# Pacing of the key transposes for the second half of the prompt inside the mLSTM chunk loop

A Trainium2 kernel in Tile, reviewed for correctness before it was run.

## The reference

~~~python
import jax, jax.numpy as jnp
from jax import lax
import numpy as np
D_MODEL = 1024
BATCH = 1
SEQ = 1024
DEPTH = 1
DEC_BATCH = 8
DEC_SEQ = 4
PAST_LEN = 8192
PAGE_SIZE = 128
GM_WIDTH = D_MODEL
GM_GROUPS = 4
GM_CHUNK = 128
ML_HEADS = 4
ML_HEAD_DIM = D_MODEL // ML_HEADS
ML_WIDTH = ML_HEADS * ML_HEAD_DIM
ML_CHUNK = 64
CONV_W = 4
D_FF = -(-8 * D_MODEL // (3 * 256)) * 256
EPS = 1e-6
IN_SPLITS = (GM_WIDTH, GM_WIDTH, ML_WIDTH, ML_WIDTH, ML_WIDTH, ML_WIDTH, ML_HEADS, ML_HEADS, D_MODEL, D_MODEL)
IN_COLS = sum(IN_SPLITS)
kernel_name = "gated_gmlp_mlstm_hybrid_step"
def rmsnorm(x, g):
    xf = x.astype(jnp.float32)
    y = xf * lax.rsqrt(jnp.mean(xf * xf, axis=-1, keepdims=True) + EPS)
    return y.astype(x.dtype) * g
def layernorm(x, g, b):
    xf = x.astype(jnp.float32)
    mu = jnp.mean(xf, axis=-1, keepdims=True)
    var = jnp.mean(jnp.square(xf - mu), axis=-1, keepdims=True)
    return ((xf - mu) * lax.rsqrt(var + EPS)).astype(x.dtype) * g + b
def head_norm(h, g):
    mu = jnp.mean(h, axis=-1, keepdims=True)
    var = jnp.mean(jnp.square(h - mu), axis=-1, keepdims=True)
    return (h - mu) * lax.rsqrt(var + EPS) * g.reshape(ML_HEADS, ML_HEAD_DIM).astype(jnp.float32)
def gmlp_spatial(u, v, w_s, b_s, L):
    B, T, W = v.shape
    n_chunks = T // L
    ws = jnp.tril(w_s[:, :L, :L])
    vb = v.reshape(B, n_chunks, L, GM_GROUPS, W // GM_GROUPS)
    s = jnp.einsum('gts,bnsgc->bntgc', ws, vb) + b_s[:, :L].T[None, None, :, :, None]
    return u * s.reshape(B, T, W)
def causal_conv(xp, w, b, T):
    out = b
    for j in range(CONV_W):
        out = out + w[j] * xp[:, j:j + T]
    return out
def mlstm_chunkwise(q, k, v, i_pre, logf, C0, n0, m0, L):
    B, T, H, DH = q.shape
    N = T // L
    to_chunks = lambda a: a.reshape(B, N, L, H, DH).transpose(1, 0, 3, 2, 4)
    gate_chunks = lambda a: a.reshape(B, N, L, H).transpose(1, 0, 3, 2)
    mask = jnp.tril(jnp.ones((L, L), dtype=bool))
    def step(carry, inp):
        C, n, m = carry
        qc, kc, vc, ic, fc = inp
        bcum = jnp.cumsum(fc, axis=-1)
        dmat = bcum[..., :, None] - bcum[..., None, :] + ic[..., None, :]
        dmat = jnp.where(mask, dmat, -jnp.inf)
        inter = bcum + m[..., None]
        m_t = jnp.maximum(inter, jnp.max(dmat, axis=-1))
        w_inter = jnp.exp(inter - m_t)
        s = jnp.exp(dmat - m_t[..., None]) * jnp.einsum('bhtd,bhsd->bhts', qc, kc)
        num = w_inter[..., None] * jnp.einsum('bhvd,bhtd->bhtv', C, qc) + jnp.einsum('bhts,bhsv->bhtv', s, vc)
        den = w_inter * jnp.einsum('bhd,bhtd->bht', n, qc) + jnp.sum(s, axis=-1)
        h = num / jnp.maximum(jnp.abs(den), jnp.exp(-m_t))[..., None]
        b_last = bcum[..., -1]
        tail = b_last[..., None] - bcum + ic
        m_new = jnp.maximum(b_last + m, jnp.max(tail, axis=-1))
        decay = jnp.exp(b_last + m - m_new)
        w_in = jnp.exp(tail - m_new[..., None])
        C_new = decay[..., None, None] * C + jnp.einsum('bhs,bhsv,bhsd->bhvd', w_in, vc, kc)
        n_new = decay[..., None] * n + jnp.einsum('bhs,bhsd->bhd', w_in, kc)
        return (C_new, n_new, m_new), h
    (C, n, m), h = lax.scan(step, (C0, n0, m0),
                            (to_chunks(q), to_chunks(k), to_chunks(v), gate_chunks(i_pre), gate_chunks(logf)))
    h = h.transpose(1, 0, 3, 2, 4).reshape(B, T, H, DH)
    return h, C, n, m
def hybrid_layer(x, conv_state, C0, n0, m0, gm_chunk, ml_chunk,
                 g_norm1, w_in, b_i, b_f, ln_g, ln_b, w_s, b_s, conv_w, conv_b, hn_g,
                 b_gate, w_proj_a, w_proj_b, w_out, g_norm2, w_ffn_in, w_ffn_out):
    B, T, _ = x.shape
    h = rmsnorm(x, g_norm1)
    z = h @ w_in
    bounds = np.cumsum(IN_SPLITS)[:-1].tolist()
    u_gm, v_gm, q_raw, k_raw, v_ml, o_ml, i_raw, f_raw, ga, gb = jnp.split(z, bounds, axis=-1)
    u = jax.nn.gelu(u_gm, approximate=False)
    v_n = layernorm(jax.nn.gelu(v_gm, approximate=False), ln_g, ln_b)
    a_out = gmlp_spatial(u, v_n, w_s, b_s, gm_chunk)
    qk_raw = jnp.concatenate([q_raw, k_raw], axis=-1)
    qk_pad = jnp.concatenate([conv_state.astype(qk_raw.dtype), qk_raw], axis=1)
    conv_new = qk_pad[:, -(CONV_W - 1):]
    qk = jax.nn.silu(causal_conv(qk_pad, conv_w, conv_b, T))
    q = qk[..., :ML_WIDTH].reshape(B, T, ML_HEADS, ML_HEAD_DIM).astype(jnp.float32)
    k = (qk[..., ML_WIDTH:].reshape(B, T, ML_HEADS, ML_HEAD_DIM).astype(jnp.float32)
         * (ML_HEAD_DIM ** -0.5))
    vm = v_ml.reshape(B, T, ML_HEADS, ML_HEAD_DIM).astype(jnp.float32)
    i_pre = (i_raw + b_i).astype(jnp.float32)
    logf = jax.nn.log_sigmoid((f_raw + b_f).astype(jnp.float32))
    hm, C, n, m = mlstm_chunkwise(q, k, vm, i_pre, logf,
                                  C0.astype(jnp.float32), n0.astype(jnp.float32), m0.astype(jnp.float32),
                                  ml_chunk)
    hm = head_norm(hm, hn_g).reshape(B, T, ML_WIDTH).astype(x.dtype)
    b_out = jax.nn.sigmoid(o_ml) * hm
    merged = (jax.nn.sigmoid(ga + b_gate[0]) * (a_out @ w_proj_a)
              + jax.nn.sigmoid(gb + b_gate[1]) * (b_out @ w_proj_b))
    x = x + merged @ w_out
    h2 = rmsnorm(x, g_norm2)
    gt, up = jnp.split(h2 @ w_ffn_in, 2, axis=-1)
    x = x + (jax.nn.silu(gt) * up) @ w_ffn_out
    return x, v_n, conv_new, C, n, m
def setup_inputs(seed: int = 0) -> dict:
    key = jax.random.key(seed)
    ks = jax.random.split(key, 32)
    nrm = lambda k, shape, s: jax.random.normal(k, shape, jnp.float32) * s
    f32 = jnp.float32
    inputs = {
        "x_prompt": nrm(ks[0], (BATCH, SEQ, D_MODEL), 1.0),
        "x_sample": nrm(ks[1], (DEC_BATCH, DEC_SEQ, D_MODEL), 1.0),
        "state_conv": nrm(ks[2], (DEPTH, DEC_BATCH, CONV_W - 1, 2 * ML_WIDTH), 1.0),
        "state_C": nrm(ks[3], (DEPTH, DEC_BATCH, ML_HEADS, ML_HEAD_DIM, ML_HEAD_DIM), ML_HEAD_DIM ** -0.5),
        "state_n": nrm(ks[4], (DEPTH, DEC_BATCH, ML_HEADS, ML_HEAD_DIM), 0.5),
        "state_m": nrm(ks[5], (DEPTH, DEC_BATCH, ML_HEADS), 1.0),
        "g_norm1": 1.0 + nrm(ks[6], (DEPTH, D_MODEL), 0.02),
        "w_in": nrm(ks[7], (DEPTH, D_MODEL, IN_COLS), D_MODEL ** -0.5),
        "b_i": nrm(ks[8], (DEPTH, ML_HEADS), 0.1),
        "b_f": jnp.linspace(3.0, 6.0, ML_HEADS, dtype=f32)[None, :] + nrm(ks[9], (DEPTH, ML_HEADS), 0.1),
        "ln_g": 1.0 + nrm(ks[10], (DEPTH, GM_WIDTH), 0.02),
        "ln_b": nrm(ks[11], (DEPTH, GM_WIDTH), 0.02),
        "w_s": nrm(ks[12], (DEPTH, GM_GROUPS, GM_CHUNK, GM_CHUNK), GM_CHUNK ** -0.5),
        "b_s": 1.0 + nrm(ks[13], (DEPTH, GM_GROUPS, GM_CHUNK), 0.02),
        "conv_w": nrm(ks[14], (DEPTH, CONV_W, 2 * ML_WIDTH), CONV_W ** -0.5),
        "conv_b": nrm(ks[15], (DEPTH, 2 * ML_WIDTH), 0.02),
        "hn_g": 1.0 + nrm(ks[16], (DEPTH, ML_WIDTH), 0.02),
        "b_gate": nrm(ks[17], (DEPTH, 2, D_MODEL), 0.02),
        "w_proj_a": nrm(ks[18], (DEPTH, GM_WIDTH, D_MODEL), GM_WIDTH ** -0.5),
        "w_proj_b": nrm(ks[19], (DEPTH, ML_WIDTH, D_MODEL), ML_WIDTH ** -0.5),
        "w_out": nrm(ks[20], (DEPTH, D_MODEL, D_MODEL), D_MODEL ** -0.5),
        "g_norm2": 1.0 + nrm(ks[21], (DEPTH, D_MODEL), 0.02),
        "w_ffn_in": nrm(ks[22], (DEPTH, D_MODEL, 2 * D_FF), D_MODEL ** -0.5),
        "w_ffn_out": nrm(ks[23], (DEPTH, D_FF, D_MODEL), D_FF ** -0.5),
        "g_final": 1.0 + nrm(ks[24], (D_MODEL,), 0.02),
    }
    return inputs
def reference(x_prompt, x_sample, state_conv, state_C, state_n, state_m,
              g_norm1, w_in, b_i, b_f, ln_g, ln_b, w_s, b_s, conv_w, conv_b, hn_g,
              b_gate, w_proj_a, w_proj_b, w_out, g_norm2, w_ffn_in, w_ffn_out, g_final):
    Bp, Tp, _ = x_prompt.shape
    Ts = x_sample.shape[1]
    xp, xs = x_prompt, x_sample
    conv_p, C_p, n_p, m_p = [], [], [], []
    conv_s, C_s, n_s, m_s, v_s = [], [], [], [], []
    for l in range(DEPTH):
        w = (g_norm1[l], w_in[l], b_i[l], b_f[l], ln_g[l], ln_b[l], w_s[l], b_s[l], conv_w[l], conv_b[l],
             hn_g[l], b_gate[l], w_proj_a[l], w_proj_b[l], w_out[l], g_norm2[l], w_ffn_in[l], w_ffn_out[l])
        zc = jnp.zeros((Bp, CONV_W - 1, 2 * ML_WIDTH), xp.dtype)
        zC = jnp.zeros((Bp, ML_HEADS, ML_HEAD_DIM, ML_HEAD_DIM), jnp.float32)
        zn = jnp.zeros((Bp, ML_HEADS, ML_HEAD_DIM), jnp.float32)
        zm = jnp.zeros((Bp, ML_HEADS), jnp.float32)
        xp, _, cp, Cp, np_, mp = hybrid_layer(xp, zc, zC, zn, zm, GM_CHUNK, min(ML_CHUNK, Tp), *w)
        xs, vgs, cs, Cs, ns, ms = hybrid_layer(xs, state_conv[l], state_C[l], state_n[l], state_m[l],
                                               Ts, Ts, *w)
        conv_p.append(cp); C_p.append(Cp.astype(state_C.dtype)); n_p.append(np_.astype(state_n.dtype))
        m_p.append(mp.astype(state_m.dtype))
        conv_s.append(cs); C_s.append(Cs.astype(state_C.dtype)); n_s.append(ns.astype(state_n.dtype))
        m_s.append(ms.astype(state_m.dtype)); v_s.append(vgs)
    y_prompt = rmsnorm(xp, g_final)
    y_sample = rmsnorm(xs, g_final)
    return (y_prompt, y_sample,
            jnp.stack(conv_p), jnp.stack(C_p), jnp.stack(n_p), jnp.stack(m_p),
            jnp.stack(conv_s), jnp.stack(C_s), jnp.stack(n_s), jnp.stack(m_s), jnp.stack(v_s))
_first_inputs = setup_inputs
def setup_inputs(seed=0):
    import zlib
    import numpy as np
    out = dict(_first_inputs(seed))
    spreads = {}
    factors = {'ln_g': 2.91,
     'ln_b': 2.83,
     'b_s': 7.238,
     'hn_g': 8.0,
     'b_gate': 8.0,
     'g_norm2': 3.985,
     'g_final': 2.852}
    for name, (base, spread) in spreads.items():
        noise = np.random.default_rng([zlib.crc32(name.encode()), seed]).standard_normal(out[name].shape)
        drawn = base * np.exp(spread * noise) if base else spread * noise
        out[name] = __import__('jax').numpy.asarray(drawn.astype(out[name].dtype))
    for name, factor in factors.items():
        out[name] = (out[name] * factor).astype(out[name].dtype)
    return out
_narrow_inputs = setup_inputs
def setup_inputs(seed=0):
    out = dict(_narrow_inputs(seed))
    wider = {'ln_g': 3.27, 'ln_b': 3.27, 'b_s': 3.2, 'hn_g': 3.58, 'g_final': 3.2}
    for name, times in wider.items():
        mean = out[name].mean()
        out[name] = (mean + times * (out[name] - mean)).astype(out[name].dtype)
    return out
_drawn_inputs = setup_inputs
def setup_inputs(seed=0):
    import zlib
    import numpy as np
    out = dict(_drawn_inputs(seed))
    spreads = {}
    factors = {}
    for name, (base, spread) in spreads.items():
        noise = np.random.default_rng([zlib.crc32(name.encode()), seed]).standard_normal(out[name].shape)
        drawn = base * np.exp(spread * noise) if base else spread * noise
        out[name] = __import__('jax').numpy.asarray(drawn.astype(out[name].dtype))
    for name, factor in factors.items():
        out[name] = (out[name] * factor).astype(out[name].dtype)
    return out
~~~

## The kernel before

This version read memory that it had not written, or went out of bounds:

~~~text
RuntimeError: Attempt to read data for sbuf tensor kt_1769 (id: 195) accessed memory that's potentially conflicting with
  - raw_qk_1415 (line 63, id: 168)
~~~

Parts that the change does not touch are left out, as marked.

~~~python
from collections import deque
from contextlib import ExitStack, nullcontext
import concourse.bass as bass
import concourse.tile as tile
from concourse import mybir
from concourse._compat import with_exitstack
from concourse.masks import make_identity
F32 = mybir.dt.float32
F32R = mybir.dt.float32r
AF = mybir.ActivationFunctionType
ALU = mybir.AluOpType
P = 128
D = 1024
TP = 1024
TS = 32
T = TP + TS
KT = D // P
H = 4
DH = 256
CW = 352
NB = 8
LT = 4
DFF = 2816
NF = DFF // P
EPS = 1e-6
NEG = -3.0e38
NWARM = 23
NCST = 4
FCH = ((0, 512), (512, 256), (768, 288))
REDO = (6, 7)
SLOTS = 34
NSTD = 1
NFT = 5
HT = T // 2
HC = HT // 2
SLOT_W = 1088
COL = dict(u=0, vg=8, q=16, k=24, v=32, o=40, ga=48, gb=56)
# ... lines 38 to 46 left out
):
    nc = tc.nc
    PE, V, A, G, SP = nc.tensor, nc.vector, nc.scalar, nc.gpsimd, nc.sync
    sp = ctx.enter_context(tc.tile_pool(name="slots", bufs=SLOTS))
    wp = ctx.enter_context(tc.tile_pool(name="wp", bufs=2))
    cp = ctx.enter_context(tc.tile_pool(name="cp", bufs=1))
    mp = ctx.enter_context(tc.tile_pool(name="mp", bufs=2))
    scoped = ctx.enter_context(ExitStack())
    lp = scoped.enter_context(tc.tile_pool(name="lp", bufs=2))
    fp = None
    pm = ctx.enter_context(tc.tile_pool(name="pm", bufs=2, space=bass.MemoryType.PSUM))
    banks = ctx.enter_context(ExitStack())
    pa = banks.enter_context(tc.tile_pool(name="pa", bufs=2, space=bass.MemoryType.PSUM))
    pw = None
    dp = ctx.enter_context(tc.tile_pool(name="dp", bufs=1, space=bass.MemoryType.DRAM))
    def S(name, dt=F32):
        return sp.tile([P, SLOT_W], dt, tag="s", name=name)
    def bank(name):
        return pm.tile([P, 512], F32, tag="sm", name=name)
    def f(ap):
        return ap.bitcast(F32)
    sig_d = [dp.tile([KT, P, T], F32, name=f"sig{i}_d") for i in range(2)]
    a_d = dp.tile([KT, P, T], F32, name="a_d")
    b_d = dp.tile([KT, P, T], F32, name="b_d")
    x2_d = dp.tile([KT, P, T], F32, name="x2_d")
    act_d = dp.tile([NF, P, T], F32, name="act_d")
    pm_d = dp.tile([KT, P, T], F32, name="pm_d")
    nm_d = dp.tile([36, P], F32, name="nm_d")
    wi_d = dp.tile([36, P], F32, name="wi_d")
    dec_d = dp.tile([64], F32, name="dec_d")
    qs_d = dp.tile([H, TS, DH], F32, name="qs_d")
    rs_d = dp.tile([9, P], F32, name="rs_d")
    idn = cp.tile([P, P], F32, name="idn")
    vec = cp.tile([P, 40], F32, name="vec")
    vall = lp.tile([P, 472], F32, bufs=1, name="vall")
    gbias, cvw, scT = vall[:, 0:8].unsqueeze(1), vall[:, 8:88], vall[:, 88:472]
    r01 = cp.tile([P, 2], F32, name="r01")
    gat = lp.tile([P, 9, 8], F32, bufs=1, name="gat")
    cols = lp.tile([P, 4, 36], F32, bufs=1, name="cols")
    decB = lp.tile([P, 64], F32, bufs=1, name="decB")
    decS = cp.tile([NB, H], F32, name="decS")
    maskneg = lp.tile([P, P], F32, bufs=1, name="maskneg")
    masks_s = cp.tile([TS, TS], F32, name="masks_s")
    bsel = cp.tile([TS, TS], F32, name="bsel")
    bm4 = cp.tile([P, NB], F32, name="bm4")
    ncol = cp.tile([P, 8], F32, name="ncol")
    wsS = cp.tile([TS, 4, TS], F32, name="wsS")
    ones = cp.tile([P, 1], F32, name="ones")
# ... lines 95 to 116 left out
    def rstd_cols(ss, n, name, scale=1.0 / D):
        w = ss.shape[1]
        v = mp.tile([P, 9], F32, tag="rs_v", name=name + "_v")
        V.tensor_scalar(v[:n, :w], ss, scale, EPS, op0=ALU.mult, op1=ALU.add)
        return rsqrt_cols(v[:n, :w], n, w, name)
    def rsqrt_cols(v, n, w, name):
        s = mp.tile([P, 9], F32, tag="rs_s", name=name + "_s")
        A.activation(s[:n, :w], v, AF.Sqrt)
        r = mp.tile([P, 9], F32, tag="rs_r", name=name + "_r")
        V.reciprocal(r[:n, :w], s[:n, :w])
        t = mp.tile([P, 9], F32, tag="rs_t", name=name + "_t")
# ... lines 128 to 133 left out
    class TJob(Job):
# ... lines 135 to 138 left out
        def prep(self, i, raw):
            kt = self.kt
            self.wh = wp.tile([P, KT, P], F32R, tag="wh", name="wh")
            self.wl = wp.tile([P, KT, P], F32R, tag="wl", name="wl")
            A.activation(self.wh[:, :kt], raw[:, :kt], AF.Copy)
            V.tensor_tensor(self.wl[:, :kt], raw[:, :kt], f(self.wh[:, :kt]), op=ALU.subtract)
        def run(self):
            acc = pa.tile([P, 3, 512], F32, tag="acc", name="acc")
# ... lines 147 to 171 left out
    def fold(o, n):
        r = mp.tile([TS, 264], F32, tag="fold", bufs=1, name="fold")
# ... lines 174 to 176 left out
    class AJob(Job):
# ... lines 178 to 201 left out
        def run(self):
            n = self.n
            for g in range(3):
                acc = pa.tile([P, 3, 512], F32, tag="acc", name="acc_a")
# ... lines 206 to 217 left out
    class VStart(Job):
# ... lines 219 to 224 left out
        def run(self):
            vs = [new_v(h) for h in range(2)]
            accs = {}
            for t, q in [(t, q) for t in range(9) for q in range(2)]:
# ... lines 229 to 231 left out
                if q == 0:
                    accs[t] = pa.tile([P, 3, 512], F32, tag="acc", name="acc_v")
# ... lines 234 to 258 left out
    def load_to(n):
        while state["loaded"] < min(n, len(parts)):
            i = state["loaded"]
            src, job, _ = parts[i]
            raw = wp.tile([P, KT, P], F32, tag="wh" if i == 3 else "raw", bufs=2 if i == 3 else 3, name="raw")
# ... lines 264 to 289 left out
    def setup_consts():
        V.memset(ones, 1.0)
        warm = mp.tile([P, 1], F32, tag="ss", name="warm")
# ... lines 293 to 317 left out
    def load_x(t):
        n = P if t < 8 else TS
        xt[t] = wp.tile([P, D], F32, tag="wl", name=f"x{t}")
# ... lines 321 to 326 left out
    def norm_x(grp):
        w = len(grp)
        cols_n = sum(P if t < 8 else TS for t in grp)
        ss = mp.tile([P, 2], F32, tag="ss", name="ss")
        if grp[-1] == 8:
            V.memset(ss, 1.0)
        for i, t in enumerate(grp):
            n = P if t < 8 else TS
            sq = lp.tile([P, D], mybir.dt.bfloat16, tag="cst", bufs=NCST, name="sq")
# ... lines 336 to 338 left out
    def spread(grp, r):
        rb = bank("rb_ps")
        for i, t in enumerate(grp):
            n = P if t < 8 else TS
            rw = lp.tile([P, P], F32, tag="sT", name="rw")
# ... lines 344 to 381 left out
    def conv_evac(kind, h, dt, dst):
        ct = 8 * kind + 2 * h + dt
        def ev(acc):
# ... lines 385 to 399 left out
            co = lp.tile([P, 27], F32, tag="co", name="co")
# ... lines 401 to 403 left out
            cs = lp.tile([P, TS], F32, tag="cs", bufs=5, name="cs")
# ... lines 405 to 422 left out
    def gates():
        bc = [P, 9, 4]
        W = 36
# ... lines 426 to 435 left out
        V.reciprocal(z, z)
        V.tensor_tensor(z, e, z, op=ALU.mult)
        V.tensor_tensor(z2, z, z, op=ALU.mult)
        V.tensor_scalar(acc, z2, 1.0 / 17, None, op0=ALU.mult)
        for c in (15, 13, 11, 9, 7, 5, 3):
            V.scalar_tensor_tensor(acc, acc, 1.0 / c, z2, op0=ALU.add, op1=ALU.mult)
        V.scalar_tensor_tensor(acc, acc, 1.0, z, op0=ALU.add, op1=ALU.mult)
        V.tensor_scalar(fp, fp, 0.0, None, op0=ALU.min)
        V.scalar_tensor_tensor(lg[:, 0, :], acc, -2.0, fp, op0=ALU.mult, op1=ALU.add)
        yield
        yield
        ps = bank("g_ps")
        tr(ps[:W, 0:P], lg[:, 0, :])
        tr(ps[:W, P:2 * P], lg[:, 1, :])
        Ra, Rb = S("rowsA"), S("rowsB")
        def row(R, i):
            return R[:, i * P:(i + 1) * P]
        b_, g_, a_, Min, M, ML, R0, RA = (row(Ra, i) for i in range(8))
        t0, t1, t2, nM, wi, dcy = (row(Rb, i) for i in range(6))
        V.memset(R0[:W], 1.0)
        V.memset(RA[:W], 0.0)
        V.memset(R0[32:W].rearrange("p (b t) -> p b t", t=LT)[:, 0:NB, 0:1], 0.0)
        V.memset(RA[32:W].rearrange("p (b t) -> p b t", t=LT)[:, 0:NB, 0:1], NEG)
        V.tensor_tensor_scan(b_[:W], R0[:W], ps[:W, 0:P], 0.0, op0=ALU.mult, op1=ALU.add)
        V.memset(b_[32:W, TS:], 0.0)
        V.tensor_tensor(g_[:W], ps[:W, P:2 * P], b_[:W], op=ALU.subtract)
        V.tensor_tensor_scan(a_[:W], RA[:W], g_[:W], NEG, op0=ALU.add, op1=ALU.max)
        yield
        yield
        ps = bank("gm_ps")
        tr(ps[0:1, 0:32], a_[:32, P - 1:P])
        tr(ps[0:1, 32:64], b_[:32, P - 1:P])
        ab = mp.tile([1, 64], F32, tag="ab", bufs=1, name="ab")
        mrow = mp.tile([1, W], F32, tag="mrow", bufs=1, name="mrow")
        V.memset(mrow[:, 0:4], 0.0)
        V.tensor_copy(ab, ps[0:1, 0:64])
        aL = ab[:, 0:32].rearrange("p (j h) -> p j h", h=4)
        bL = ab[:, 32:64].rearrange("p (j h) -> p j h", h=4)
        mo = mrow[:, 4:36].rearrange("p (j h) -> p j h", h=4)
        for h in range(H):
            V.tensor_tensor_scan(mo[:, :, h], aL[:, :, h], bL[:, :, h], 0.0, op0=ALU.max, op1=ALU.add)
        SP.dma_start(m_prompt, mrow[:, 32:36])
        yield
        yield
        ps = bank("gi_ps")
        tr(ps[:32, 0:1], mrow[:, 0:32])
        V.tensor_copy(Min[:32], ps[:32, 0:1].to_broadcast([32, P]))
        V.memset(Min[32:W], 0.0)
        stm = mp.tile([W, NB, 1], F32, tag="stm", bufs=1, name="stm")
        SP.dma_start(stm[32:W, :, 0], state_m)
        def grp(r):
            return r[32:W, 0:TS].rearrange("p (b t) -> p b t", t=LT)
        V.tensor_copy(grp(Min), stm[32:W].to_broadcast([4, NB, LT]))
        V.tensor_tensor(M[:W], a_[:W], Min[:W], op=ALU.max)
        V.tensor_copy(ML[:32], M[:32, P - 1:P].to_broadcast([32, P]))
        V.tensor_copy(ML[32:W], M[32:W])
        V.tensor_copy(grp(ML), grp(M)[:, :, LT - 1:LT].to_broadcast([4, NB, LT]))
        V.tensor_tensor(t0[:W], g_[:W], ML[:W], op=ALU.subtract)
        V.tensor_tensor(t1[:W], b_[:W], M[:W], op=ALU.add)
        SP.dma_start(m_sample, grp(t1)[:, :, LT - 1], allow_slow_non_contiguous=True)
        V.tensor_tensor(t2[:W], Min[:W], M[:W], op=ALU.subtract)
        V.tensor_scalar(nM[:W], M[:W], -1.0, None, op0=ALU.mult)
        V.tensor_tensor(dcy[:W], Min[:W], ML[:W], op=ALU.subtract)
        A.activation(wi[:W], t2[:W], AF.Exp)
        A.activation(dcy[:W], dcy[:W], AF.Exp)
        SP.dma_start(nm_d, nM[:W])
        SP.dma_start(wi_d, wi[:W])
        SP.dma_start(dec_d[0:32].unsqueeze(1), dcy[:32, 0:1], allow_slow_non_contiguous=True)
        SP.dma_start(dec_d[32:64].rearrange("(h b) -> h b", b=NB), grp(dcy)[:, :, 0],
                     allow_slow_non_contiguous=True)
        SP.dma_start(decB, dec_d.unsqueeze(0).to_broadcast([P, 64]))
        SP.dma_start(decS, dec_d[32:64].rearrange("(h b) -> b h", b=NB), allow_slow_non_contiguous=True)
        yield
        yield
        ps = bank("gc_ps")
        for i, r in enumerate((g_, t0, t1, t2)):
            tr(ps[:, W * i:W * (i + 1)], r[:W])
        c2 = cols.rearrange("p a n -> p (a n)")
        V.tensor_copy(c2[:, 0:W], ps[:, 0:W])
        A.activation(c2[:, W:2 * W], ps[:, W:2 * W], AF.Exp)
        V.tensor_scalar(c2[:, W:2 * W], c2[:, W:2 * W], 0.0625, None, op0=ALU.mult)
        A.activation(c2[:, 2 * W:3 * W], ps[:, 2 * W:3 * W], AF.Exp, scale=-1.0)
        A.activation(c2[:, 3 * W:4 * W], ps[:, 3 * W:4 * W], AF.Exp)
        yield
    def colv(i, j, h, n=P):
        return cols[:n, i, 4 * j + h:4 * j + h + 1]
    lead = {}
    def kt_block(kt, k, g, i):
        dt, a, b = i // 16, i // 4 % 4, i % 4
        x = k[dt][32 * a:32 * a + 32, 512 * g:512 * (g + 1)].rearrange("p (j t) -> p j t", t=P)
        V.transpose(out=kt[32 * b:32 * b + 32, :, dt, 32 * a:32 * a + 32],
                    in_=x[:, :, 32 * b:32 * b + 32])
    def new_kt():
        return S("kt")[:, :D].rearrange("p (j a c) -> p j a c", a=2, c=P)
    def mlstm_lead(h, k):
        E, wb, kt = S("E"), S("wb"), new_kt()
        lead[h] = (E, wb, kt)
        for dst, src in ((E, nm_d), (wb, wi_d)):
            SP.dma_start(dst[:, :TP].rearrange("p (j t) -> p j t", t=P),
                         src[0:32].rearrange("(j h) t -> h j t", h=H)[h:h + 1].to_broadcast([P, 8, P]))
            SP.dma_start(dst[:, TP:T], src[32 + h:33 + h, 0:TS].to_broadcast([P, TS]))
        yield
        for n in range(6):
            for i in range(16 * n // 6, 16 * (n + 1) // 6):
                kt_block(kt, k, 0, i)
            yield
        E3 = E[:, :TP].rearrange("p (j t) -> p j t", t=P)
        V.tensor_tensor(E3, E3, maskneg.unsqueeze(1).to_broadcast([P, 8, P]), op=ALU.add)
        V.tensor_tensor(E[:TS, TP:T], E[:TS, TP:T], masks_s, op=ALU.add)
        for j in range(8):
            A.activation(E3[:, j], E3[:, j], AF.Exp, bias=colv(0, j, h))
        A.activation(E[:TS, TP:T], E[:TS, TP:T], AF.Exp, bias=colv(0, 8, h, TS))
        yield
        for n in range(6):
            for i in range(16 + 16 * n // 6, 16 + 16 * (n + 1) // 6):
                kt_block(kt, k, 0, i)
            yield
    def mlstm(h, q, k, so):
        E, wb, kt0 = lead.pop(h)
        E3 = E[:, :TP].rearrange("p (j t) -> p j t", t=P)
        vs = vtiles.pop(h)
        def vt(j):
            return vs[j // 3][:, j % 3]
        cst = {}
        def load_c(b):
            c = lp.tile([P, 2, DH], F32, tag="cst", bufs=NCST, name="cst")
            SP.dma_start(c, state_C[0, b, h].rearrange("(v p) d -> p v d", p=P))
            cst[b] = c
        qk = {}
        Cx = [None, None, None]
        kts, vsp = {0: kt0}, []
        def split(hi, lo, x, eng=V):
            A.activation(hi, x, AF.Copy)
            return eng.tensor_tensor(lo, x, f(hi), op=ALU.subtract).ins
        def mm3(o, l, r, start, stop):
            mm(o, l[0], r[0], start, False)
            mm(o, l[0], r[1], False, False)
            mm(o, l[1], r[0], False, stop)
        def s1(j):
            js = slice(P * j, P * (j + 1))
            b = bank("s_ps")
            for dt in range(2):
                mm(b[:, 0:P], k[dt][:, js], q[dt][:, js], dt == 0, dt == 1)
            sT = lp.tile([P, 2, P], F32R, tag="sT", name="sT")
            V.scalar_tensor_tensor(E3[:, j], b[:, 0:P], 0.0625, E3[:, j], op0=ALU.mult, op1=ALU.mult)
            after = [split(sT[:, 0], sT[:, 1], E3[:, j])]
            kt = kts[j // 4][:, j % 4].rearrange("p a c -> p (a c)")
            kw = lp.tile([P, 2, DH], F32R, tag="cst", bufs=NCST, name="kw")
            A.activation(kw[:, 0], kt, AF.Copy, scale=colv(1, j, h))
            after.append(V.scalar_tensor_tensor(kw[:, 1], kt, colv(1, j, h), f(kw[:, 0]),
                                                op0=ALU.mult, op1=ALU.subtract).ins)
            if j == 0:
                vsp.append(S("vsp", F32R)[:, :1032].rearrange("p (b i n) -> p b i n", b=2, n=258))
            v2 = [vsp[0][:, j % 2, i] for i in range(2)]
            split(*v2, vt(j)[:, 0:258])
            qw = None
            if j > 0:
                qw = lp.tile([P, 2, 2 * P], F32R, tag="cst", bufs=NCST, name="qw")
                for dt in range(2):
                    G.tensor_tensor(q[dt][:, js], q[dt][:, js], wb[:, js], op=ALU.mult)
                    split(*(qw[:, i, P * dt:P * (dt + 1)] for i in range(2)), q[dt][:, js], G)
            qk[j] = (sT, kw, qw, v2)
            return after
        def s2(j):
            sT, kw, qw, vp = qk.pop(j)
            C0 = Cx[0]
            C1 = lp.tile([P, 2, 258], F32, tag="Cx", name="Cx")
            us = []
            for dt in range(2):
                u = bank("u_ps")
                mm3(u[:, 0:258], [kw[:, i, P * dt:P * (dt + 1)] for i in range(2)], vp, True, True)
                if C0 is None:
                    i = V.tensor_copy(C1[:, dt], u[:, 0:258])
                else:
                    i = V.scalar_tensor_tensor(C1[:, dt], C0[:, dt], decB[:, 4 * j + h:4 * j + h + 1],
                                               u[:, 0:258], op0=ALU.mult, op1=ALU.add)
            Cx[1] = C1
            return [i.ins], (sT, qw, vp)
        def s3(j, sT, qw, vp):
            C0 = Cx[0]
            n = bank("n_ps")
            mm3(n[:, 0:258], [sT[:, i] for i in range(2)], vp, True, C0 is None)
            if C0 is not None:
                for dt in range(2):
                    mm3(n[:, 0:258], [qw[:, i, P * dt:P * (dt + 1)] for i in range(2)],
                        [Cx[2][:, i, dt] for i in range(2)], False, dt == 1)
            A.activation(vt(j)[:, 0:258], n[:, 0:258], AF.Copy)
            Cx[0] = Cx[1]
            if j < 7:
                Cx[2] = lp.tile([P, 2, 2, 258], F32R, tag="Cs", bufs=1, name="Cs")
                return [split(Cx[2][:, 0], Cx[2][:, 1], Cx[0])]
        for _ in range(7):
            yield
        after = s1(0)
        kts[1] = new_kt()
        left = list(range(32))
        def turn(after):
            with ExitStack() as behind:
                for i in after:
                    behind.enter_context(tc.issue_after(i))
                for i in left[:3]:
                    kt_block(kts[1], k, 1, i)
                del left[:3]
        yield
        yield
        turn(after)
        for j in range(8):
            if j < 7:
                turn(s1(j + 1))
                yield
            after, sq = s2(j)
            turn(after)
            yield
            after = s3(j, *sq)
            if left:
                turn(after)
            yield
        for b in range(3):
            load_c(b)
        for dt in range(2):
            SP.dma_start(C_prompt[h, dt], Cx[0][:, dt, 0:256])
        G.tensor_copy(ncol[:, 2 * h:2 * h + 2], Cx[0][:, :, 256])
        yield
        b = bank("st_ps")
        for dt in range(2):
            tr(b[:TS, P * dt:P * (dt + 1)], q[2 + dt])
            tr(b[:TS, DH + P * dt:DH + P * (dt + 1)], k[2 + dt])
        qS = lp.tile([TS, DH], F32, tag="qw", name="qS")
        kS = lp.tile([TS, DH], F32, tag="qw", name="kS")
        A.activation(qS, b[:TS, 0:DH], AF.Copy)
        V.tensor_scalar(kS, b[:TS, DH:2 * DH], colv(1, 8, h, TS), None, op0=ALU.mult)
        SP.dma_start(qs_d[h], qS)
        qb = {}
        def load_q(bb):
            t = S("qb")
            SP.dma_start(t[:, :LT * DH].rearrange("p (t d) -> p t d", d=DH),
                         qs_d[h, LT * bb:LT * (bb + 1)].unsqueeze(0).to_broadcast([P, LT, DH]))
            qb[bb] = t
        load_q(0)
        nS = lp.tile([TS, DH], F32, tag="Cx", name="nS")
        SP.dma_start(nS, state_nr[h])
        K4 = lp.tile([P, DH], F32R, tag="K4", bufs=1, name="K4")
        V4 = lp.tile([P, DH], F32R, tag="V4", bufs=1, name="V4")
        A.activation(K4[0:32], kS, AF.Copy)
        A.activation(K4[32:64], kS, AF.Copy)
        V.tensor_tensor(K4[64:96], kS, f(K4[0:32]), op=ALU.subtract)
        V.tensor_tensor(K4[96:128], kS, f(K4[0:32]), op=ALU.subtract)
        v8 = vt(8)[:TS, 0:DH]
        A.activation(V4[0:32], v8, AF.Copy)
        A.activation(V4[64:96], v8, AF.Copy)
        V.tensor_tensor(V4[32:64], v8, f(V4[0:32]), op=ALU.subtract)
        V.tensor_tensor(V4[96:128], v8, f(V4[0:32]), op=ALU.subtract)
        yield
        b = bank("ss_ps")
        for dt in range(2):
            mm(b[:TS, 0:TS], k[2 + dt], q[2 + dt], dt == 0, dt == 1)
        mm(b[:TS, 128:128 + DH], bsel, kS, True, True)
        sS = lp.tile([TS, TS], F32, tag="sS", bufs=1, name="sS")
        V.scalar_tensor_tensor(sS, b[:TS, 0:TS], 0.0625, E[:TS, TP:T], op0=ALU.mult, op1=ALU.mult)
        nn = lp.tile([NB, DH], F32, tag="Cx", name="nn")
        SP.dma_start(nn, state_n[0, :, h])
        V.scalar_tensor_tensor(nn, nn, decS[:, h:h + 1], b[:NB, 128:128 + DH], op0=ALU.mult, op1=ALU.add)
        SP.dma_start(n_sample[0, :, h], nn)
        junk = lp.tile([P, DH], F32, tag="junk", bufs=1, name="junk")
        denI = lp.tile([TS, 1], F32, tag="denI", bufs=1, name="denI")
        V.tensor_tensor_reduce(junk[:TS], qS, nS, 1.0, 0.0, ALU.mult, ALU.add, denI)
        V.tensor_tensor(denI, denI, colv(3, 8, h, TS), op=ALU.mult)
        yield
        numI = lp.tile([P, 2, TS], F32, tag="numI", bufs=1, name="numI")
        for bb in range(NB):
            if bb + 1 < NB:
                load_q(bb + 1)
            km = lp.tile([P, DH], F32R, tag="kw", name="km")
            G.tensor_scalar(km, f(K4), bm4[:, bb:bb + 1], None, op0=ALU.mult)
            c = cst.pop(bb)
            qq = qb.pop(bb)
            for t in range(LT):
                for v in range(2):
                    V.tensor_tensor_reduce(junk, c[:, v], qq[:, DH * t:DH * (t + 1)], 1.0, 0.0,
                                           ALU.mult, ALU.add, numI[:, v, LT * bb + t:LT * bb + t + 1])
                yield
            b = bank("cu_ps")
            for v in range(2):
                mm(b[:, DH * v:DH * (v + 1)], V4[:, P * v:P * (v + 1)], km, True, True)
            c2 = c.rearrange("p v d -> p (v d)")
            dc = 32 + NB * h + bb
            V.scalar_tensor_tensor(c2, c2, decB[:, dc:dc + 1], b, op0=ALU.mult, op1=ALU.add)
            SP.dma_start(C_sample[0, bb, h].rearrange("(v p) d -> p v d", p=P), c)
            if bb + 3 < NB:
                load_c(bb + 3)
        yield
        V.tensor_tensor(numI, numI, wb[:, TP:T].unsqueeze(1).to_broadcast([P, 2, TS]), op=ALU.mult)
        yield
        b = bank("sn_ps")
        for v in range(2):
            mm(b[:TS, P * v:P * (v + 1)], numI[:, v], idn, True, False)
            mm(b[:TS, P * v:P * (v + 1)], sS, vt(8)[:TS, P * v:P * (v + 1)], False, True)
        mm(b[:TS, 256:257], sS, vt(8)[:TS, 256:257], True, True)
        A.activation(vt(8)[:TS, 0:256], b[:TS, 0:256], AF.Copy)
        V.tensor_tensor(vt(8)[:TS, 256:257], b[:TS, 256:257], denI, op=ALU.add)
        yield
        while len(so) < 2:
            yield
        den = mp.tile([P, 9], F32, tag="den", bufs=1, name="den")
        dv = mp.tile([P, 9], F32, tag="dv", bufs=1, name="dv")
        st = mp.tile([P, 9, 6], F32, tag="st", bufs=1, name="st")
        mv = mp.tile([P, 9, 2], F32, tag="mv", bufs=1, name="mv")
        V.memset(den, 1.0)
        V.memset(mv, 0.0)
        for g in range(2):
            V.tensor_copy(den[:, 3 * g:3 * g + 3], vs[g][:, :, 256])
        V.tensor_copy(den[:, 6:8], vs[2][:, 0:2, 256])
        V.tensor_copy(den[:TS, 8:9], vs[2][:TS, 2, 256:257])
        V.scalar_tensor_tensor(den, den, -1.0, den, op0=ALU.mult, op1=ALU.max)
        V.tensor_tensor(den, den, cols[:, 2].rearrange("p (j h) -> p j h", h=H)[:, :, h], op=ALU.max)
        V.reciprocal(den, den)
        for j in range(9):
            n = P if j < 8 else TS
            V.bn_stats(st[:n, j], vt(j)[:n, 0:256])
            V.bn_aggr(mv[:n, j], st[:n, j])
        yield
        V.tensor_tensor(dv, den, den, op=ALU.mult)
        V.tensor_tensor(dv, dv, mv[:, :, 1], op=ALU.mult)
        V.tensor_scalar(dv, dv, EPS, None, op0=ALU.add)
        r = rsqrt_cols(dv, P, 9, "hn")
        V.tensor_tensor(den, den, r, op=ALU.mult)
        for j in range(9):
            n = P if j < 8 else TS
            V.tensor_scalar(vt(j)[:n, 0:256], vt(j)[:n, 0:256], mv[:n, j, 0:1], den[:n, j:j + 1],
                            op0=ALU.subtract, op1=ALU.mult)
        yield
        for dt in range(2):
            for g in range(3):
                b = bank("hT_ps")
                js = range(4 * g, min(4 * g + 4, 9))
                w = 0
                for j in js:
                    n = P if j < 8 else TS
                    tr(b[:, w:w + n], vt(j)[:n, P * dt:P * (dt + 1)])
                    w += n
                o = so[dt][:, 512 * g:512 * g + w]
                V.scalar_tensor_tensor(o, b[:, :w], hnc(2 * h + dt), o, op0=ALU.mult, op1=ALU.mult)
                yield
            SP.dma_start(b_d[2 * h + dt], so[dt][:, :T])
    vn = {}
    vst = cp.tile([P, 9, 4, 6], F32, name="vst")
    def vg_evac(qr):
        def ev(g, acc):
            for j in range(3):
                t = 3 * g + j
                n = P if t < 8 else TS
                if qr == 0:
                    vn[t] = S(f"vn{t}")
                o = vn[t][:n, DH * qr:DH * (qr + 1)]
                A.activation(o, fold(acc[:, j], DH)[:, 0:DH] if t == 8 else acc[:n, j, 0:DH], AF.Gelu)
                V.bn_stats(vst[:n, t, qr], o)
        return ev
    gm = {}
    def ln_setup():
        gm["g"], gm["b"] = S("ln_g"), S("ln_b")
        SP.dma_start(gm["g"][:, :D], ln_g.to_broadcast([P, D]))
        SP.dma_start(gm["b"][:, :D], ln_b.to_broadcast([P, D]))
    def ln_all():
        ln_setup()
        mv = mp.tile([P, 9, 2], F32, tag="mv", bufs=1, name="lmv")
        V.memset(mv, 1.0)
        for t in range(9):
            n = P if t < 8 else TS
            V.bn_aggr(mv[:n, t], vst[:n, t].rearrange("p a b -> p (a b)"))
        dv = mp.tile([P, 9], F32, tag="dv", bufs=1, name="ldv")
        V.tensor_scalar(dv, mv[:, :, 1], EPS, None, op0=ALU.add)
        r = rsqrt_cols(dv, P, 9, "ln")
        ws_setup()
        yield
        for t in range(9):
            n = P if t < 8 else TS
            x = vn[t][:n, :D]
            V.scalar_tensor_tensor(x, x, mv[:n, t, 0:1], gm["g"][:n, :D], op0=ALU.subtract, op1=ALU.mult)
            V.scalar_tensor_tensor(x, x, r[:n, t:t + 1], gm["b"][:n, :D], op0=ALU.mult, op1=ALU.add)
            yield
        SP.dma_start(gm_v_sample, vn[8][:TS, :D])
        gm.pop("g"), gm.pop("b")
        yield
    def ws_setup():
        ws = S("ws")
        SP.dma_start(ws[:, 0:512], w_s)
        SP.dma_start(ws[:, 512:1024], b_s.rearrange("o g t -> o (g t)").to_broadcast([P, 512]))
        w3 = ws[:, 0:512].rearrange("p (g t) -> p g t", t=P)
        G.affine_select(out=w3, in_=w3, pattern=[[0, 4], [1, P]], compare_op=ALU.is_ge,
                        fill=0.0, base=0, channel_multiplier=-1)
        G.memset(wsS, 0.0)
        for bb in range(NB):
            SP.dma_start(wsS[LT * bb:LT * (bb + 1), :, LT * bb:LT * (bb + 1)], w3[0:LT, :, 0:LT],
                         allow_slow_non_contiguous=True)
        gm["w"] = w3
        gm["bs"] = ws[:, 512:1024].rearrange("p (g t) -> p g t", t=P)
    def spatial(ct, u):
        g = ct // 2
        csl = slice(P * ct, P * (ct + 1))
        sb = S("sb")
        for half in range(2):
            b = bank("sp_ps")
            for n in range(4):
# ... lines 839 to 927 left out
    def rms2():
# ... lines 929 to 932 left out
        ss = mp.tile([P, 9], F32, tag="ss9", bufs=1, name="ss9")
# ... lines 934 to 944 left out
        rr = mp.tile([9, P], F32, tag="rr", bufs=1, name="rr")
# ... lines 946 to 952 left out
    def full():
        return fp.tile([P, T], F32, tag="ft", bufs=NFT, name="ft")
# ... lines 955 to 1025 left out
    class SJob(Job):
        XF = (raw_form(0, 0), t_form(2), raw_form(4, 0), t_form(1), t_form(3), raw_form(4, HT), t_form(4))
# ... lines 1028 to 1040 left out
        def sum4(self, name, x, y, op):
            t = fp.tile([P, 4, P], F32, tag="s4", bufs=4, name="s4")
# ... lines 1043 to 1061 left out
        def form(self, n):
            w = wp.tile([P, KT, P], F32R, tag=("wh", "wl")[(self.base + n) % 2], name="wf")
# ... lines 1064 to 1067 left out
        def run(self):
            both = {r: pw.tile([P, 2, 512], F32, tag="sw", bufs=3, name=f"acc_{r}")[:, :, :HC] for r in "ABD"}
# ... lines 1070 to 1128 left out
    class FinalJob(Job):
# ... lines 1130 to 1133 left out
        def prep(self, i, raw):
            wh, wl = ((S(n, F32R) if i > 1 else fp.tile([P, T], F32R, tag="ft", bufs=NFT, name=n))[:, :D].rearrange(
# ... lines 1136 to 1153 left out
        def run(self):
# ... lines 1155 to 1158 left out
            for c0, w in FCH:
                cs = slice(c0, c0 + w)
                js = list(range(KT))
                if c0 == FCH[0][0]:
                    os = {}
                    for j in range(6):
                        if j % 3 == 0:
                            acc = pa.tile([P, 3, 512], F32, tag="acc", name="acc_f")
# ... lines 1167 to 1183 left out
        def out(self, t):
            n = P if t < 8 else TS
            y = S("y")
            ss = mp.tile([P, 1], F32, tag="fss", name="fss")
            if t == 8:
                bs = [bank("f_ps") for _ in range(2)]
                s2 = mp.tile([P, 2], F32, tag="ss", name="fs2")
# ... lines 1191 to 1202 left out
            b = pa.tile([P, 3, 512], F32, tag="acc", name="f_ps")
# ... lines 1204 to 1215 left out
    graw = lp.tile([P, KT, 8], F32, tag="Cx", name="graw")
# ... lines 1217 to 1318 left out
    def enter_ffn():
        nonlocal fp
        scoped.close()
        fp = ctx.enter_context(tc.tile_pool(name="fp", bufs=2))
# ... lines 1323 to 1330 left out
    def enter_s():
# ... lines 1332 to 1334 left out
        pa, pw = None, banks.enter_context(tc.tile_pool(name="pw", bufs=3, space=bass.MemoryType.PSUM))
    def leave_s():
        nonlocal pa, pw
        banks.close()
        pw, pa = None, banks.enter_context(tc.tile_pool(name="pb", bufs=2, space=bass.MemoryType.PSUM))
# ... lines 1340 to 1385 left out
    xh = [S("xc0a")[:, :512], wp.tile([P, D], F32, tag="wh", name="xc0b")[:, :512]]
    wq = {}
    for q in range(2):
        SP.dma_start(xh[q], x_tok[:, 512 * q:512 * (q + 1)])
        for i in range(2):
            wq[i, q] = lp.tile([P, 4, P], F32, tag="cst", bufs=NCST, name="wq")
# ... lines 1392 to 1400 left out
    wz = lp.tile([P, 512], mybir.dt.bfloat16, tag="Cs", bufs=1, name="wz")
# ... lines 1402 to 1463 left out
_OUTS = [("y_prompt", (TP, D)), ("y_sample", (TS, D)), ("conv_out", (16, P, 27)), ("C_prompt", (H, 2, P, DH)),
# ... lines 1465 to 1503 left out
def kernel(**inputs):
# ... lines 1505 to 1510 left out
    for name, a in _arrange({k: _np.asarray(v) for k, v in inputs.items()}).items():
        arrays[f"in_{name}_dram"] = a
        args.append(nc.dram_tensor(f"in_{name}_dram", a.shape, mybir.dt.from_np(a.dtype), kind="ExternalInput").ap())
    for name, shape in _OUTS:
        args.append(nc.dram_tensor(f"out_{name}_dram", shape, F32, kind="ExternalOutput").ap())
# ... lines 1516 to 1520 left out
~~~

## The change

Each head needs its keys with time on partitions, made by 32×32 VectorE transposes: 32 blocks for chunks 0 to 3 and 32 more for chunks 4 to 7. The first set is prepared in `mlstm_lead`. The second is spread through the chunk loop in small portions, each queued behind the VectorE work of a step by `tc.issue_after`, so that it fills gaps without delaying the recurrence. The change sets the portion to four blocks per `turn`, so the second key tile is complete after eight turns.

~~~diff
--- before.py
+++ after.py
@@ -632,11 +632,11 @@
         def turn(after):
             with ExitStack() as behind:
                 for i in after:
                     behind.enter_context(tc.issue_after(i))
-                for i in left[:3]:
+                for i in left[:4]:
                     kt_block(kts[1], k, 1, i)
-                del left[:3]
+                del left[:4]
         yield
         yield
         turn(after)
         for j in range(8):
~~~

## The check

The check is the build for the chip, then a run in the instruction-level simulator with its race detector on. The run must end, and the outputs must be finite and agree with the reference within bounds. The ways it can end:

A. it passes
B. a data race: two accesses to the same memory (SBUF, PSUM or DRAM) that nothing orders, a PSUM bank conflict among them
C. a semaphore race: a wait that different increments can meet, or an increment or clear that is not ordered with a wait and can change what the wait sees
D. deadlock or hang: instructions wait on each other for ever, whether the build finds the cycle, the simulator stops, or the run times out
E. NaN or inf turns up in an output or on the way
F. wrong values: finite, but they differ from the reference by more than the check allows
G. a read of memory that was never written or still holds another tile's data, or an access out of bounds
H. the build refuses the kernel: no space, an operand or instruction that the hardware rules do not allow, or a check of the builder such as low-precision accumulation
I. the chip stops the program with an error

## The review, before the run

**What the change touches.** `kts[1]` is a slot tile of tag "s". Only `kt_block(kts[1], k, 1, i)` writes it. It is read in `s1(j)` for j ≥ 4 through `kt = kts[j // 4][:, j % 4]`, by a ScalarE copy and a VectorE `scalar_tensor_tensor`. Tile orders these reads only behind writes that have already been traced. All 32 blocks must therefore be emitted before `s1(4)` is called.

**Counting turns.** One `turn(after)` runs before the loop. Trips j = 0, 1 and 2 each run a turn after `s1(j+1)`, one after `s2(j)` and, while `left` is non-empty, one after `s3(j)`. In trip 3, `turn(s1(j + 1))` evaluates `s1(4)` before entering `turn`. That leaves 1 + 3·3 = 10 turns in time.
- At three blocks per turn, 30 blocks are written. Blocks 30 and 31 (dt 1, a 3, b 2 and 3) are missing: partitions 64–127, the last 32 columns. Those bytes would still belong to an earlier tenant of the slot, which matches the reported conflict with `raw_qk`.
- At four per turn, 32 blocks are done after turn 8, which is `turn(s1(3))` in trip 2. Slice and `del` both use 4, so no block is skipped or repeated.

**Coverage of 32 blocks.** `dt, a, b = i // 16, i // 4 % 4, i % 4` visits 2·4·4 combinations. Each writes 32 partitions, all four j, one dt and 32 columns. Together they fill [128, 4, 2, 128], the full 1024 columns of `new_kt`. The source slice `512 * g` with g = 1 covers chunks 4 to 7. Safe.

**Empty turns.** After turn 8, `turn` still enters `issue_after` with nothing to trace. The earlier version also had empty turns, after its eleventh, and it was built and reached the simulator. `s3(7)` returns None, but `if left:` is false by then. Safe.

**Edges and deadlock.** `after` holds VectorE instructions: the subtract of `split`, the `kw[:, 1]` operation, the `C1` update and the `Cx[2]` split. The transposes are on VectorE too, so the edges follow program order. Nothing in an `after` list depends on a transpose traced later. The first write of `kts[1]` is still in the first turn, so slot order among "s" tiles is unchanged. No cycle is added.

**Reuse in flight.** `k[dt]` is only read by matmuls and transposes; GpSimd changes `q` in place, not `k`. The lookahead holds kw and qw for two chunks, exactly `NCST` = 4, and `sT` for two chunks, matching its default of two buffers. Neither count depends on the portion. `vsp` alternates halves with `j % 2`, and Tile tracks the reuse.

**Hardware rules and numerics.** A transpose has one SBUF input, so the hazard of two inputs starting in different quadrants does not arise. It moves bits without rounding, so a complete `kts[1]` gives the intended keys. PSUM use is unchanged.

**Least trusted place.** The first key tile, `kt0`, is filled by the separate generator `mlstm_lead`. Its two loops cover 0–15 and 16–31 completely, but `s1(0)` relies on that generator having finished. The code that drives both is not shown. The message names only a `kt` tile, so it could in principle be `kt0`. The shortage of two blocks in `kts[1]` is certain, however, and explains the message by itself. A smaller doubt is whether the earlier stop hid a later fault in the sample part or in later heads.

Chances: A 84%, B 3%, C 1%, D 3%, E 1%, F 3%, G 4%, H 1%, I 0%.

Forecast: A

## The result

The version passed the check. It also gave the right result on a Trainium2 chip.

## Why

The risky place is the second key tile, `kts[1]`. It is filled in pieces by `kt_block(kts[1], k, 1, i)` and read whole, chunk by chunk, in `s1`. For j from 4 to 7, `kt = kts[j // 4][:, j % 4]` is all 128 partitions and all 256 columns of one chunk. Both the ScalarE copy into `kw[:, 0]` and the VectorE operation into `kw[:, 1]` read it.

Tile orders a read behind the writes already traced. A transpose traced after the read cannot supply its bytes. The number of blocks emitted before `s1(4)` is called therefore decides the matter.

One `turn(after)` precedes the loop. Trip 0 adds turns 2 to 4, trip 1 adds turns 5 to 7, and trip 2 begins with turn 8, `turn(s1(3))`. Up to two more would follow in trip 2 while blocks remained. In trip 3, `turn(s1(j + 1))` evaluates its argument first, so `s1(4)` is traced before turn 11 can emit anything. Ten turns are available.

- With `left[:3]`, ten turns emit 30 blocks. Blocks 30 and 31 are emitted by turn 11, after the read. They are dt 1, a 3, b 2 and 3: partitions 64 to 127, columns 96 to 127 of the second half, in each of the four chunks.
- With `left[:4]`, eight turns emit all 32, and the last is turn 8. Three is too few and four is the smallest portion that fits in ten turns.

The earlier run supports this. It stopped on a read of a `kt` tile whose bytes conflicted with `raw_qk`, another tile taken from the slots. The change alters only the portion, and the check then passed. That points to `kts[1]` rather than `kt0`, since the filling of `kt0` in `mlstm_lead` is untouched.

The 32 indices cover the tile exactly: `dt, a, b = i // 16, i // 4 % 4, i % 4` gives 2·4·4 different blocks, each 32 partitions by 32 columns over four chunks. The source slice `512 * g` with g = 1 is the second half of the prompt. Changing the slice alone, with `del left[:3]` kept, would have repeated blocks and reached only block 30 in ten turns, so block 31 would have come too late. That variant was not run.

The ordering edges are harmless. The lists passed to `turn` hold VectorE instructions from `split`, `kw[:, 1]` and the `C1` update, all traced before the transposes put behind them. Such an edge points backwards in program order, and here it closes no cycle.

The first write of `kts[1]` is in the first turn in both versions, so its place in the slot order stays where it was. The lookahead buffers also keep their counts: two `kw` and two `qw` fill the four `NCST` slots, and two `sT` fill the two default ones.

The code that drives the generators is left out, so the finish of `mlstm_lead` before `s1(0)` cannot be traced on the page; the pass shows that it holds here. No timing was shown, so the cost of the larger portion is not settled.

## On a chip

This version also gave the right result on a Trainium2 chip, so little stays open for it. Same-engine reads are one thing to check on a chip: the Trainium skill's page "VectorE: DVE Perf Modes" reports VectorE reading data that the preceding VectorE operation had just written as stale on the chip when no semaphore stands between them. That the transposes and the `kw[:, 1]` read are covered rests on Tile's generated waits and on that chip run.

## The review in hindsight

The review was right, and the deciding step was the turn count: "That leaves 1 + 3·3 = 10 turns in time." It depended on seeing that in `turn(s1(j + 1))` the argument is evaluated first, so the turn sharing the line with `s1(4)` comes too late. From there 30 against 32 blocks explained the earlier error, and 32 after turn 8 closed it.

The review kept open whether the message meant `kt0`. It named that doubt and its limit, the driver that is not printed. The pass after a change that leaves `kt0` alone settles it in favour of `kts[1]`.

## What to carry to other kernels

When a tile is filled in portions spread through a loop, count the portions emitted before the first read is traced and multiply by the portion size; the pieces emitted by then must cover every byte which that read takes, and the same holds for each later read. Here each block spans all four chunks, so the first read already needs all 32. Watch lines such as `turn(s1(j + 1))`, where the reader is an argument and so is traced before the work that the call emits. Tile orders a read only behind writes already traced, so a late piece, where the tile has not written those bytes before, shows up as bytes never written or bytes of an earlier tile, not as a wait.
